# A change to a kernel

A Trainium2 kernel in Tile. Each change is traced through the code before it is run; then its result is given, and at the end why.

## The inputs

From the reference program:

~~~python
D_MODEL = 1024
BATCH = 1
SEQ = 512
DEPTH = 2
CHUNK = 64
Q_BLOCK = 128
D_MIX = D_MODEL
SSD_WIDTH = D_MIX // 2
SSD_HEAD_DIM = 64
SSD_HEADS = SSD_WIDTH // SSD_HEAD_DIM
SSD_GROUPS = 2
SSD_HPG = SSD_HEADS // SSD_GROUPS
SSD_STATE = 128
SSD_CONV = 4
SSD_CONV_DIM = SSD_WIDTH + 2 * SSD_GROUPS * SSD_STATE
SSD_IN = SSD_WIDTH + SSD_CONV_DIM + SSD_HEADS
FOX_WIDTH = D_MIX // 4
FOX_HEAD_DIM = 64
FOX_HEADS = FOX_WIDTH // FOX_HEAD_DIM
FOX_IN = 3 * FOX_WIDTH + FOX_HEADS
SCONV_WIDTH = D_MIX - SSD_WIDTH - FOX_WIDTH
SCONV_K = 3
SCONV_IN = 3 * SCONV_WIDTH
D_IN_PROJ = SSD_IN + FOX_IN + SCONV_IN
D_FF = 2816
ALPHA = (2 * DEPTH) ** 0.25
BETA = (8 * DEPTH) ** -0.25
LN_EPS = 1e-5
RMS_EPS = 1e-5
N_SUB = 3
kernel_name = "hybrid_ssd_fox_shortconv_macaron_deepnorm_adaln"
_first_inputs = setup_inputs
_narrow_inputs = setup_inputs
~~~

The reference program's inputs, by name, type and shape:

~~~text
x: float32 [1, 512, 1024]
c: float32 [1, 1024]
ln_in_g: float32 [1024]
ln_in_b: float32 [1024]
ada_w: float32 [2, 1024, 9216]
ada_b: float32 [2, 9216]
ffn1_w_in: float32 [2, 1024, 5632]
ffn1_w_out: float32 [2, 2816, 1024]
mix_w_in: float32 [2, 1024, 3084]
mix_w_out: float32 [2, 1024, 1024]
ssd_conv_w: float32 [2, 4, 1024]
ssd_conv_b: float32 [2, 1024]
ssd_dt_bias: float32 [2, 8]
ssd_a_log: float32 [2, 8]
ssd_d: float32 [2, 8]
ssd_norm_g: float32 [2, 512]
fox_f_bias: float32 [2, 4]
sconv_w: float32 [2, 3, 256]
ffn2_w_in: float32 [2, 1024, 5632]
ffn2_w_out: float32 [2, 2816, 1024]
ln_g: float32 [2, 3, 1024]
ln_b: float32 [2, 3, 1024]
~~~

## The kernel

This version passes the check below. Parts that the changes do not touch are left out, as marked.

~~~python
from contextlib import ExitStack
import concourse.bass as bass
import concourse.tile as tile
from concourse import mybir
from concourse._compat import with_exitstack
from concourse.masks import make_identity
F32 = mybir.dt.float32
F32R = mybir.dt.float32r
BF16 = mybir.dt.bfloat16
AF = mybir.ActivationFunctionType
ALU = mybir.AluOpType
AX = mybir.AxisListType
P = 128
D = 1024
T = 512
NT = T // P
KD = D // P
DFF = 2816
NPAIR = DFF // 256
DEPTH = 2
ALPHA = (2 * DEPTH) ** 0.25
LN_EPS = 1e-5
RMS_EPS = 1e-5
NEG = -1.0e30
NLONG = 26
NTMP = 7
NW = 7
LAG = 3
WSZ = 1072
C_Z, C_XS, C_B, C_C, C_DT = 0, 512, 1024, 1280, 1536
C_Q, C_K, C_V, C_F = 1544, 1800, 2056, 2312
C_SB, C_SC, C_SX = 2316, 2572, 2828
class InOrder:
    def __init__(self, tc, eng):
        self.tc, self.eng, self.prev, self.on = tc, eng, None, False
    def __getattr__(self, name):
        f = getattr(self.eng, name)
        def call(*a, **k):
            ins = f(*a, **k)
            if self.on:
                if self.prev is not None:
                    issue_after(self.tc, ins, self.prev)
                self.prev = ins
            return ins
        return call
def issue_after(tc, ins, prev):
    tc.add_manual_dep(ins.ins, prev.ins.name,
                      mybir.DependencyInfo(mybir.DependencyClass.NoSync, mybir.DependencyReason.DATA),
                      reason="issue order")
@with_exitstack
def trunk(ctx, tc, x, c, ln_in_g, ln_in_b, ada_w, ada_b, ffn1_w_in, ffn1_w_out,
# ... lines 52 to 54 left out
    nc = tc.nc
    pool, sp = nc.gpsimd, nc.sync
    pe, dve, act = (InOrder(tc, e) for e in (nc.tensor, nc.vector, nc.scalar))
    const = ctx.enter_context(tc.tile_pool(name="const", bufs=1))
    rawp = ctx.enter_context(tc.tile_pool(name="rawp", bufs=2))
    adap = ctx.enter_context(tc.tile_pool(name="adap", bufs=2))
    whp = ctx.enter_context(tc.tile_pool(name="whp", bufs=NW))
    wlp = ctx.enter_context(tc.tile_pool(name="wlp", bufs=NW))
    lp = ctx.enter_context(tc.tile_pool(name="lp", bufs=NLONG))
    tp = ctx.enter_context(tc.tile_pool(name="tp", bufs=NTMP))
    hp = ctx.enter_context(tc.tile_pool(name="hp", bufs=1))
    sm = ctx.enter_context(tc.tile_pool(name="sm", bufs=3))
    psa = ctx.enter_context(tc.tile_pool(name="psa", bufs=4, space=bass.MemoryType.PSUM))
    psb = ctx.enter_context(tc.tile_pool(name="psb", bufs=4, space=bass.MemoryType.PSUM))
    def pa(shape, name):
        return psa.tile(shape, F32, tag="a", name=name)
    def pb(shape, name):
        return psb.tile(shape, F32, tag="b", name=name)
    def slot(shape, dt, name):
        return lp.tile(shape, dt, tag="s", name=name)
    def tmp(shape, name, dt=F32):
        return tp.tile(shape, dt, tag="t", name=name)
    def mm3(ps, lh, ll, rh, rl, first, last):
        pe.matmul(ps, ll, rh, start=first, stop=False)
        pe.matmul(ps, lh, rl, start=False, stop=False)
        pe.matmul(ps, lh, rh, start=False, stop=last)
    def after(ins, prev):
        if prev is not None:
            issue_after(tc, ins, prev)
    ident = const.tile([P, P], F32, name="ident")
    make_identity(nc, ident)
    ones = const.tile([P, P], F32, name="ones")
    pool.memset(ones, 1.0)
    mhalf = const.tile([P, 2], F32, name="mhalf")
    pool.memset(mhalf, -0.5)
    cT = const.tile([P, KD], F32, name="cT")
    xt = [const.tile([P, D], F32, name=f"x{t}") for t in range(NT)]
    def load_x(t):
        sp.dma_start(xt[t], x[0, t * P:(t + 1) * P, :])
    R_CW, R_CB, R_SW, NROW = 72, 104, 112, 118
    vT = [const.tile([P, NROW], F32, name=f"vT{l}") for l in range(DEPTH)]
    lnT = const.tile([P, 96], F32, name="lnT")
    firstT = const.tile([P, 32], F32, name="firstT")
    def rows_v(l):
        rows = slot([NROW, P], F32, f"rows{l}")
        act.dma_start(rows[0:72, :], ada_b[l].rearrange("(r p) -> r p", p=P))
        act.dma_start(rows[R_CW:R_CB, :], ssd_conv_w[l].rearrange("k (c p) -> (k c) p", p=P))
        act.dma_start(rows[R_CB:R_SW, :], ssd_conv_b[l].rearrange("(c p) -> c p", p=P))
        act.dma_start(rows[R_SW:NROW, :], sconv_w[l].rearrange("k (c p) -> (k c) p", p=P))
        return rows
    def rows_ln():
        rows = slot([96, P], F32, "rowsl")
        act.dma_start(rows[0:48, :], ln_g.rearrange("l j (r p) -> (l j r) p", p=P))
        act.dma_start(rows[48:96, :], ln_b.rearrange("l j (r p) -> (l j r) p", p=P))
        return rows
    def rows_first():
        rows = slot([32, P], F32, "rowsf")
        sp.dma_start(rows[0:16, :], ada_b[0, 0:2 * D].rearrange("(r p) -> r p", p=P))
        sp.dma_start(rows[16:24, :], ln_in_g.rearrange("(r p) -> r p", p=P))
        sp.dma_start(rows[24:32, :], ln_in_b.rearrange("(r p) -> r p", p=P))
        return rows
    def columns(dst, rows):
        n = rows.shape[0]
        ps = pb([P, n], f"pv_{dst.tensor.name}")
        pe.transpose(ps, rows, ident[0:n, 0:n])
        dve.tensor_copy(dst, ps)
    identb = const.tile([P, P], BF16, name="identb")
    onesr = const.tile([P, P], F32R, name="onesr")
    upper = const.tile([P, P], F32, name="upper")
    slowr = const.tile([P, P], F32R, name="slowr")
    slow = const.tile([P, P], F32, name="slow")
    selr = const.tile([100, 4, P], F32R, name="selr")
    negmb = const.tile([P, P], BF16, name="negmb")
    sgn12 = const.tile([P, 12], F32, name="sgn12")
    def masks():
        dve.tensor_copy(identb, ident)
        dve.tensor_copy(onesr, ones)
        pool.affine_select(upper, ones, pattern=[[1, P]], compare_op=ALU.is_ge, fill=0.0,
                           base=0, channel_multiplier=-1)
        pool.affine_select(slow, ones, pattern=[[-1, P]], compare_op=ALU.is_gt, fill=0.0,
                           base=0, channel_multiplier=1)
        dve.tensor_copy(slowr, slow)
        negm = tmp([P, P], "negm")
        pool.memset(negm, 0.0)
        dve.tensor_copy(selr, negm[0:100, 0:4].unsqueeze(2).to_broadcast([100, 4, P]))
        for o in (0, 32, 64, 96):
            dve.tensor_copy(selr[o:o + 4], ident[o:o + 4, o:o + 4].unsqueeze(2).to_broadcast([4, 4, P]))
        pool.affine_select(negm, negm, pattern=[[-1, P]], compare_op=ALU.is_ge, fill=NEG,
                           base=0, channel_multiplier=1)
        dve.tensor_copy(negmb, negm)
        pool.memset(sgn12[:, 0:4], -1.0)
        pool.memset(sgn12[:, 4:12], 1.0)
    bias12, na12, dbc = [], [], []
    def small_loads(l):
        b = const.tile([P, 12], F32, name=f"bias12{l}")
        sp.dma_start(b[:, 0:4], fox_f_bias[l].partition_broadcast(P))
        sp.dma_start(b[:, 4:12], ssd_dt_bias[l].partition_broadcast(P))
        bias12.append(b)
        na = const.tile([P, 12], F32, name=f"na12{l}")
        sp.dma_start(na[:, 4:12], ssd_a_log[l].partition_broadcast(P))
        pool.memset(na[:, 0:4], -1.0)
        na12.append(na)
        d = const.tile([P, 8], F32, name=f"dbc{l}")
        sp.dma_start(d, ssd_d[l].partition_broadcast(P))
        dbc.append(d)
    gates = {}
    aff = {}
    modA = [None] * 7
    modB = [None] * 7
    ln_done = [None]
    def ada_acc(l, col):
        w = ada_w[l].rearrange("(p k) f -> p k f", k=KD)
        acc = [slot([P, 512], F32, f"acc{l}_{col}_{h}") for h in range(2)]
        for k in range(KD):
            raw = adap.tile([P, D], F32, tag="ra", name=f"ra{l}_{col}_{k}")
            sp.dma_start(raw, w[:, k, col:col + D])
            for h in range(2):
                rk = raw[:, h * 512:(h + 1) * 512]
                if k == 0:
                    after(dve.tensor_scalar(acc[h], rk, cT[:, 0:1], None, op0=ALU.mult), ln_done[0])
                else:
                    dve.scalar_tensor_tensor(acc[h], rk, cT[:, k:k + 1], acc[h],
                                             op0=ALU.mult, op1=ALU.add)
            yield acc
        for _ in range(LAG):
            yield acc
    def new_mod(s):
        modA[s] = const.tile([P, KD], F32, name=f"modA{s}")
        modB[s] = const.tile([P, KD], F32, name=f"modB{s}")
    def mod_finish(s, a, b, psc, pss):
        l, j = divmod(s, 3)
        if s == 0:
            shift, scale, g, be = (firstT[:, r + a:r + b] for r in (0, 8, 16, 24))
        else:
            r = j * 24
            shift, scale = vT[l][:, r + a:r + b], vT[l][:, r + 8 + a:r + 8 + b]
            r = 8 * (s - 1)
            g, be = lnT[:, r + a:r + b], lnT[:, 48 + r + a:48 + r + b]
        sc, sh = modA[s][:, a:b], modB[s][:, a:b]
        mt = sm.tile([P, KD], F32, tag="mtmp", name="mtmp")[:, a:b]
        dve.scalar_tensor_tensor(sc, psc, 1.0, scale, op0=ALU.add, op1=ALU.add)
        dve.tensor_tensor(sh, pss, shift, ALU.add)
        dve.tensor_tensor(mt, sc, be, ALU.mult)
        dve.tensor_tensor(sh, sh, mt, ALU.add)
        dve.tensor_tensor(sc, sc, g, ALU.mult)
    def ada_ss(s):
# ... lines 201 to 203 left out
        for which in (1, 0):
            acc = None
            for acc in ada_acc(l, (j * 3 + which) * D):
                yield
            ps = pb([P, KD], f"pm{s}_{which}")
            for k in range(KD):
                pe.matmul(ps[:, k:k + 1], acc[k // 4][:, (k % 4) * P:(k % 4 + 1) * P], ones[:, 0:1],
                          start=True, stop=True)
            if which == 1:
                sc = sm.tile([P, KD], F32, tag="sc", name="sc", bufs=2)
# ... lines 214 to 217 left out
    FIRST = ((0, 4), (4, 2), (6, 2))
    def ada_first(part):
        w = ada_w[0].rearrange("(p k) f -> p k f", k=KD)
        kk, nk = FIRST[part]
        n = nk * P
        raws = []
        for which, pl, tag in ((1, whp, "wh"), (0, wlp, "wl")):
            c0 = which * D + kk * P
            for k in range(0, KD, 2):
                if part == 0:
                    raw = pl.tile([P, 2, n], F32, tag=tag, name=f"rf{part}_{which}_{k}")
# ... lines 229 to 233 left out
    def sum_first(part, raws):
        n = FIRST[part][1] * P
        acc = [None, None]
        for which in (1, 0):
            r = raws[(1 - which) * KD:(2 - which) * KD]
            a = acc[which] = tmp([P, n], f"af{part}_{which}")
            for k in range(KD):
                if k == 0:
                    dve.tensor_scalar(a, r[0], cT[:, 0:1], None, op0=ALU.mult)
                else:
                    dve.scalar_tensor_tensor(a, r[k], cT[:, k:k + 1], a, op0=ALU.mult, op1=ALU.add)
                yield acc
    def mod_first(part, acc):
        kk, nk = FIRST[part]
        ps = pb([P, 2, nk], f"pmf{part}")
        for which in (1, 0):
            for j in range(nk):
                pe.matmul(ps[:, which, j:j + 1], acc[which][:, j * P:(j + 1) * P], ones[:, 0:1],
                          start=True, stop=True)
        return lambda: mod_finish(0, kk, kk + nk, ps[:, 1], ps[:, 0])
    def ada_gate(s):
        l, j = divmod(s, 3)
        col = (j * 3 + 2) * D
        gate = [slot([P, 512], F32, f"gate{s}_{h}") for h in range(2)]
        for h in range(2):
            sp.dma_start(gate[h], ada_b[l, col + h * 512:col + h * 512 + 512].partition_broadcast(P))
        acc = None
        for acc in ada_acc(l, col):
            yield
        for h in range(2):
            hi, lo = tmp([P, 512], "gh", F32R), tmp([P, 512], "gl", F32R)
            act.activation(hi, acc[h], AF.Copy)
            dve.tensor_tensor(lo, acc[h], hi.bitcast(F32), ALU.subtract)
            yield
            ps = pb([P, 512], f"pg{s}_{h}")
            pe.matmul(ps, onesr, hi, start=True, stop=False)
            pe.matmul(ps, onesr, lo, start=False, stop=True)
            dve.tensor_tensor(gate[h], ps, gate[h], ALU.add)
        gates[s] = gate
    def ln_vectors(s):
        g, b = (ln_in_g, ln_in_b) if s == 0 else (ln_g[(s - 1) // 3, (s - 1) % 3], ln_b[(s - 1) // 3, (s - 1) % 3])
        for n, v in (("g", g), ("b", b)):
            for h in range(2):
                a = slot([P, 512], F32, f"ln{n}{s}_{h}")
                act.dma_start(a, v[h * 512:(h + 1) * 512].partition_broadcast(P))
                aff[s, n, h] = a
    pending = []
    credit = [0.0, 0.0]
    def begin(*gens):
        pending.extend(gens)
        credit[0] = 0.0
        credit[1] = len(pending) and 2.6 if len(gens) > 2 else 1.5
    def tick():
        credit[0] += credit[1]
        while pending and credit[0] >= 1:
            try:
                next(pending[0])
                credit[0] -= 1
            except StopIteration:
                pending.pop(0)
    def drain():
        while pending:
            try:
                next(pending[0])
            except StopIteration:
                pending.pop(0)
    def load(w, c0, r0, k, n, name):
        raw = rawp.tile([P, 2048], F32, tag="raw", name="r" + name)
        v = raw[:, :k * n].rearrange("p (k f) -> p k f", f=n)
        sp.dma_start(v, w[r0:r0 + k * P, c0:c0 + n].rearrange("(k p) f -> p k f", p=P))
        return v
    last = [None]
    def split(v, name):
        a, b = v.shape[1], v.shape[2]
        wh = whp.tile([P, WSZ], F32R, tag="wh", name="h" + name)[:, :a * b].rearrange("p (a b) -> p a b", b=b)
        wl = wlp.tile([P, WSZ], F32R, tag="wl", name="l" + name)[:, :a * b].rearrange("p (a b) -> p a b", b=b)
        after(act.activation(wh, v, AF.Copy), last[0])
        dve.tensor_tensor(wl, v, wh.bitcast(F32), ALU.subtract)
        return wh, wl
    def cols_unit(w, c0, name):
        v = load(w, c0, 0, KD, 256, name)
        return [split(v[:, :, j * P:(j + 1) * P], f"{name}_{j}") for j in range(2)]
    def rows_unit(w, r0, c0, nk, name):
        v = load(w, c0, r0, nk, 512, name)
        return [split(v[:, 2 * j:2 * j + 2, :], f"{name}_{j}") for j in range(nk // 2)]
    hT = [None, None]
    def new_hT(s):
        hT[0] = hp.tile([P, KD, T], F32R, tag="hh", name=f"hh{s}")
        hT[1] = hp.tile([P, KD, T], F32R, tag="hl", name=f"hl{s}")
    def ln_stat(t, h, st):
        dve.bn_stats(st[:, h, :], xt[t][:, h * 512:(h + 1) * 512])
    def new_st(t):
        return sm.tile([P, 2, 6], F32, tag=f"st{t}", name=f"st{t}", bufs=1)
    def ln_mr(st):
        mv = sm.tile([P, 2], F32, tag="mv", name="mv")
        dve.bn_aggr(mv, st)
        ve = sm.tile([P, 1], F32, tag="ve", name="ve")
        dve.tensor_scalar(ve, mv[:, 1:2], LN_EPS, None, op0=ALU.add)
        rs = sm.tile([P, 1], F32, tag="rs", name="rs")
        pool.tensor_tensor(rs, ve, mhalf[:, 0:1], ALU.pow)
        return mv[:, 0:1], rs
    def finish(t, st):
        mu, rs = ln_mr(st)
        for h in range(2):
            hs = slice(h * 512, (h + 1) * 512)
            xh = xt[t][:, hs]
            dve.scalar_tensor_tensor(xh, xh, mu, aff[6, "g", h], op0=ALU.subtract, op1=ALU.mult)
            dve.scalar_tensor_tensor(xh, xh, rs, aff[6, "b", h], op0=ALU.mult, op1=ALU.add)
            sp.dma_start(out[0, t * P:(t + 1) * P, hs], xh)
    def ln_norm(t, st):
        mu, rs = ln_mr(st)
        dve.tensor_scalar(xt[t], xt[t], mu, rs, op0=ALU.subtract, op1=ALU.mult)
    def modulate(s, t, qq=(0, 1)):
        ts = slice(t * P, (t + 1) * P)
        for q in qq:
            qs = slice(q * 4, q * 4 + 4)
            ps = pb([P, 4, P], f"ptr{s}_{t}_{q}")
            for k in range(4):
                kk = q * 4 + k
                pe.transpose(ps[:, k, :], xt[t][:, kk * P:(kk + 1) * P], ident)
            hf = tmp([P, 4, P], f"hf{s}_{t}_{q}")
            for k in range(4):
                kk = q * 4 + k
                act.activation(hf[:, k, :], ps[:, k, :], AF.Identity,
                               scale=modA[s][:, kk:kk + 1], bias=modB[s][:, kk:kk + 1])
            act.activation(hT[0][:, qs, ts], hf, AF.Copy)
            ln_done[0] = dve.tensor_tensor(hT[1][:, qs, ts], hf, hT[0][:, qs, ts].bitcast(F32), ALU.subtract)
    def transpose_first(kk):
        ps = pb([P, T], f"ptr0_{kk}")
        for t in range(NT):
            pe.transpose(ps[:, t * P:(t + 1) * P], xt[t][:, kk * P:(kk + 1) * P], ident)
        return ps
    def modulate_first(kk, ps):
        hf = tmp([P, T], f"hf0_{kk}")
        act.activation(hf, ps, AF.Identity, scale=modA[0][:, kk:kk + 1], bias=modB[0][:, kk:kk + 1])
        act_last[0] = act.activation(hT[0][:, kk, :], hf, AF.Copy)
        yield
        ln_done[0] = dve.tensor_tensor(hT[1][:, kk, :], hf, hT[0][:, kk, :].bitcast(F32), ALU.subtract)
    act_last = [None]
    st0 = [new_st(t) for t in range(NT)]
    def ln_in(t):
        ln_stat(t, 0, st0[t])
        yield
        ln_stat(t, 1, st0[t])
        mu, rs = ln_mr(st0[t])
        yield
        nb = sm.tile([P, 1], F32, tag="nb", name="nb")
        dve.scalar_tensor_tensor(nb, mu, -1.0, rs, op0=ALU.mult, op1=ALU.mult)
        act.activation(xt[t], xt[t], AF.Identity, scale=rs, bias=nb)
        yield
    def start():
# ... lines 385 to 401 left out
        def go(part, n):
            for _ in range(n):
                acc[part] = next(sums[part])
        units, banks, trs = [[], [], []], [], {}
        def lo(which, j):
            units[which].append(split(v[which][:, :, j * P:(j + 1) * P], f"{("i0_0_0", "i0_0_1", "i0_1_0")[which]}_{j}"))
        def mod(kk, *between):
            m = modulate_first(kk, trs[kk])
            next(m)
            for f in between:
                f()
            for _ in m:
                pass
        def products(k, whiches=(0, 1)):
            for which in whiches:
                for j in range(2):
                    wh, wl = units[which][j]
                    mm3(banks[which][j], wh[:, k, :], wl[:, k, :],
                        hT[0][:, k, :], hT[1][:, k, :], k == 0, k == KD - 1)
        def transposes(*kks):
            for kk in kks:
                trs[kk] = transpose_first(kk)
# ... lines 424 to 478 left out
        products(7)
        for e in (pe, dve, act):
            e.on = False
        last[0] = act_last[0]
        return banks, units[2]
    def x_affine(s, eng):
        ln_vectors(s)
        for t in range(NT):
            for h in range(2):
                xh = xt[t][:, h * 512:(h + 1) * 512]
                eng.tensor_tensor(xh, xh, aff[s, "g", h], ALU.mult)
                eng.tensor_tensor(xh, xh, aff[s, "b", h], ALU.add)
    def fold(s, ps, t, h, first, half):
        hs = slice(h * 512, (h + 1) * 512)
        gy = tmp([P, 512], "gy")
        if half:
            dve.scalar_tensor_tensor(gy, ps, 0.5, gates[s][h], op0=ALU.mult, op1=ALU.mult)
        else:
            dve.tensor_tensor(gy, ps, gates[s][h], ALU.mult)
        if first:
            dve.scalar_tensor_tensor(xt[t][:, hs], xt[t][:, hs], ALPHA, gy,
                                     op0=ALU.mult, op1=ALU.add)
        else:
            dve.tensor_tensor(xt[t][:, hs], xt[t][:, hs], gy, ALU.add)
    def by_token(ah, al):
        return lambda t: (ah[:, t * P:(t + 1) * P], al[:, t * P:(t + 1) * P])
    def ffn(s, w_in, w_out):
        for gi, grp in enumerate((range(0, 6), range(6, NPAIR))):
            acts = []
            for jp in grp:
                units, banks = [], []
                for which in range(2):
                    if s > 0 or jp > 0:
                        units.append(next_unit if (s, jp, which) == (0, 1, 0) else cols_unit(w_in, which * DFF + jp * 256, f"i{s}_{jp}_{which}"))
                        banks.append([pa([P, T], f"pf{s}_{jp}_{which}_{j}") for j in range(2)])
                    tick()
# ... lines 515 to 520 left out
                for (ka, kb, a, b, j, which) in order:
                    wh, wl = units[which][j]
                    for k in range(ka, kb):
                        mm3(banks[which][j][:, a:b], wh[:, k, :], wl[:, k, :],
                            hT[0][:, k, a:b], hT[1][:, k, a:b], k == 0, k == KD - 1)
                for j in range(2):
                    sg = tmp([P, T], "sg")
                    act.activation(sg, banks[0][j], AF.Silu)
                    af = tmp([P, T], "af")
                    dve.tensor_tensor(af, sg, banks[1][j], ALU.mult)
                    ah = slot([P, T], F32R, f"ah{s}_{jp}_{j}")
                    al = slot([P, T], F32R, f"al{s}_{jp}_{j}")
                    act.activation(ah, af, AF.Copy)
                    dve.tensor_tensor(al, af, ah.bitcast(F32), ALU.subtract)
                    acts.append(by_token(ah, al))
                if jp == 1:
                    x_affine(s, pool)
                    if s == 0:
                        masks()
                        rows = [(vT[0], rows_v(0)), (vT[1], rows_v(1)), (lnT, rows_ln())]
                        small_loads(0)
                        small_loads(1)
                if s == 0 and jp == 3:
                    for r in rows:
                        columns(*r)
            last = gi == 1
            if last:
                if s == 5:
                    ln_vectors(6)
            out_proj(s, w_out, grp[0] * 256, acts, True, not last, last)
    def out_proj(s, w_out, r0, acts, half, first, last):
        n = len(acts)
        st = [new_st(t) for t in range(NT)] if last else None
        if last and s < 5:
            new_hT(s + 1)
        for h in range(2):
            ws = []
            for a in range(0, n, 4):
                for wh, wl in rows_unit(w_out, r0 + a * P, h * 512, min(4, n - a), f"o{s}_{r0}_{h}_{a}"):
                    ws += [(wh[:, k, :], wl[:, k, :]) for k in range(2)]
                tick()
            banks = [(pa, pb)[h]([P, 512], f"po{s}_{r0}_{h}_{t}") for t in range(NT)]
            def go(ks, t):
                for k in ks:
                    mm3(banks[t], *acts[k](t), *ws[k], k == 0, k == n - 1)
            nhead = n if not (last and h == 1) else max(0, n - 10)
            for k in range(nhead):
                for t in range(NT):
                    go((k,), t)
            for t in range(NT):
                go(range(nhead, n), t)
                fold(s, banks[t], t, h, first, half)
# ... lines 573 to 583 left out
            if last and h == 1 and s < 5:
                modulate(s + 1, NT - 1)
    def mixer(s, l):
        w_in, w_out = mix_w_in[l], mix_w_out[l]
        def feat(c0, name, epi, halves=False):
            us = cols_unit(w_in, c0, name)
            banks = [pa([P, T], f"pj{name}_{j}") for j in range(2)]
            for (a, b) in (((0, 256), (256, 512)) if halves else ((0, 512),)):
                for j in range(2):
                    wh, wl = us[j]
                    for k in range(KD):
                        mm3(banks[j][:, a:b], wh[:, k, :], wl[:, k, :],
                            hT[0][:, k, a:b], hT[1][:, k, a:b], k == 0, k == KD - 1)
            for j in range(2):
                epi(j, banks[j])
        v_l = vT[l]
        def conv_silu(ci, dst):
            def epi(j, ps):
                cc = ci + j
                w = lambda k: v_l[:, R_CW + k * 8 + cc:R_CW + k * 8 + cc + 1]
                acc = slot([P, T], F32, f"cv{s}_{cc}")
                act.activation(acc, ps, AF.Identity, scale=w(3), bias=v_l[:, R_CB + cc:R_CB + cc + 1])
                for sh in (1, 2, 3):
                    dve.scalar_tensor_tensor(acc[:, sh:], ps[:, :T - sh], w(3 - sh), acc[:, sh:],
                                             op0=ALU.mult, op1=ALU.add)
                silus.append(act.activation(acc, acc, AF.Silu))
                dst[cc] = acc
            return epi
        xbc = {}
        silus = []
        v0 = sm.tile([P, NT, 12], F32, tag="v0", name="v0", bufs=1)
        us = []
        for u in range(2):
            raw = rawp.tile([P, 2048], F32, tag="raw", name=f"rm{s}v{u}")
            v = raw[:, 0:4 * 268].rearrange("p (k f) -> p k f", f=268)
            rs = slice(u * 512, (u + 1) * 512)
            sp.dma_start(v[:, :, 0:260], w_in[rs, C_V:C_V + 260].rearrange("(k p) f -> p k f", p=P))
            sp.dma_start(v[:, :, 260:268], w_in[rs, C_DT:C_DT + 8].rearrange("(k p) f -> p k f", p=P))
            us.append(split(v, f"m{s}v{u}"))
        vv = []
        for t in range(NT):
            ts = slice(t * P, (t + 1) * P)
            ps = pa([P, 268], f"pv{s}_{t}")
            for k in range(KD):
                wh, wl = us[k // 4]
                mm3(ps, hT[0][:, k, ts], hT[1][:, k, ts], wh[:, k % 4, :], wl[:, k % 4, :],
                    k == 0, k == KD - 1)
            dve.tensor_tensor(v0[:, t, :], ps[:, 256:268], bias12[l], ALU.add)
            if t % 2 == 0:
                vv.append(slot([P, 2, 256], F32, f"v{s}_{t}"))
            act.activation(vv[-1][:, t % 2, :], ps[:, 0:256], AF.Copy)
        feat(C_B, f"m{s}b", conv_silu(4, xbc), halves=True)
        feat(C_C, f"m{s}c", conv_silu(6, xbc), halves=True)
        x_affine(s, pool)
        feat(C_XS, f"m{s}x0", conv_silu(0, xbc))
        feat(C_XS + 256, f"m{s}x1", conv_silu(2, xbc))
        btok = []
        for tt in range(2):
            ps = pb([P, 2, 2, P], f"pbt{s}_{tt}")
            for t in range(2):
                for g in range(2):
                    o = (2 * tt + t) * P
                    pe.transpose(ps[:, t, g, :], xbc[4 + g][:, o:o + P], ident)
            b = slot([P, 2, 2, P], F32, f"btok{s}_{tt}")
            act.activation(b, ps, AF.Copy)
            btok.append(b)
        def s48(name):
            return sm.tile([P, NT, 12], F32, tag=name, name=name, bufs=1)
        def b48(v):
            return v[:, None, :].to_broadcast([P, NT, 12])
        av, ee, zz, z2, pp_, dt = (s48(n) for n in ("av", "ee", "zz", "z2", "ppl", "dt"))
        dve.tensor_tensor(v0, v0, b48(sgn12), ALU.mult)
        dve.scalar_tensor_tensor(av, v0, -1.0, v0, op0=ALU.mult, op1=ALU.max)
        ei = act.activation(ee, av, AF.Exp, scale=-1.0)
        for si in silus:
            after(ei, si)
        after(act.activation(na12[l][:, 4:12], na12[l][:, 4:12], AF.Exp), ei)
        dve.tensor_scalar(na12[l][:, 4:12], na12[l][:, 4:12], -1.0, None, op0=ALU.mult)
        dve.tensor_scalar(av, ee, 2.0, None, op0=ALU.add)
        dve.reciprocal(av, av)
        dve.tensor_tensor(zz, ee, av, ALU.mult)
        dve.tensor_tensor(z2, zz, zz, ALU.mult)
        dve.tensor_scalar(pp_, z2, 1.0 / 17, None, op0=ALU.mult)
        for m in (15, 13, 11, 9, 7, 5, 3):
            dve.scalar_tensor_tensor(pp_, pp_, 1.0 / m, z2, op0=ALU.add, op1=ALU.mult)
        dve.scalar_tensor_tensor(pp_, pp_, 1.0, zz, op0=ALU.add, op1=ALU.mult)
        dve.tensor_scalar(v0, v0, 0.0, None, op0=ALU.max)
        dve.scalar_tensor_tensor(dt, pp_, 2.0, v0, op0=ALU.mult, op1=ALU.add)
        a12 = s48("a12")
        dve.tensor_tensor(a12, dt, b48(na12[l]), ALU.mult)
        dt8 = dt[:, :, 4:12]
        ah, al = s48("a12h"), s48("a12l")
        dve.tensor_copy(ah.bitcast(F32R), a12)
        dve.tensor_tensor(al.bitcast(F32R), a12, ah, ALU.subtract)
        psc = pb([P, 3, NT, 8], f"pcs{s}")
        for i, m in enumerate((upper, ones, slow)):
            pe.matmul(psc[:, i], m, a12[:, :, 4:12], start=True, stop=True)
        edec = sm.tile([P, 3, NT, 8], F32, tag="edec", name="edec", bufs=1)
        act.activation(edec, psc, AF.Exp)
        psf = pb([P, NT, 4], f"pcf{s}")
        pe.matmul(psf, upper, a12[:, :, 0:4], start=True, stop=False)
        for j in range(1, NT):
            pe.matmul(psf[:, j:, :], ones, a12[:, 0:NT - j, 0:4], start=False, stop=j == NT - 1)
        cf = tmp([P, NT, 100], "cf")
        pool.memset(cf, 0.0)
        for o in (0, 32, 64, 96):
            dve.tensor_scalar(cf[:, :, o:o + 4], psf, -1.0, None, op0=ALU.mult)
        psr = pb([100, T], f"pcr{s}")
        for t in range(NT):
            pe.transpose(psr[:, t * P:(t + 1) * P], cf[:, t, :], ident)
        ncf = slot([100, T], F32R, "ncf")
        dve.tensor_copy(ncf, psr)
        for o in (32, 96):
            dve.tensor_tensor(ncf[o:o + 4], psr[o:o + 4], ncf[o:o + 4].bitcast(F32), ALU.subtract)
        xdt, xd = [], []
        for t in range(NT):
            ts = slice(t * P, (t + 1) * P)
            ps = pb([P, 8, 64], f"pxt{s}_{t}")
            for cc in range(4):
                pe.transpose(ps[:, 2 * cc:2 * cc + 2, :], xbc[cc][:, ts], ident)
            if t % 2 == 0:
                xp = adap.tile([P, 2, 8, 64], F32, tag="ra", name=f"xdt{s}_{t}")
            a = xp[:, t % 2]
            b = slot([P, 8, 64], F32, f"xd{s}_{t}")
            dve.tensor_tensor(a, ps, dt8[:, t, :].unsqueeze(2).to_broadcast([P, 8, 64]), ALU.mult)
            dve.tensor_tensor(b, ps, dbc[l].unsqueeze(2).to_broadcast([P, 8, 64]), ALU.mult)
            xdt.append(a)
            xd.append(b)
        zs = []
        def z_proj():
            ws = []
            for u in range(2):
                for wh, wl in rows_unit(w_in, u * 512, C_Z, 4, f"m{s}z{u}"):
                    ws += [(wh[:, k, :], wl[:, k, :]) for k in range(2)]
            banks = [pa([P, 512], f"pz{s}_{t}") for t in range(NT)]
            for t in range(NT):
                ts = slice(t * P, (t + 1) * P)
                for k in range(KD):
                    mm3(banks[t], hT[0][:, k, ts], hT[1][:, k, ts], *ws[k], k == 0, k == KD - 1)
            for t in range(NT):
                z = slot([P, 512], F32, f"zs{s}_{t}")
                act.activation(z, banks[t], AF.Tanh, scale=0.5)
                dve.scalar_tensor_tensor(z, z, 1.0, banks[t], op0=ALU.add, op1=ALU.mult)
                zs.append(z)
        state = []
        yT = []
        ngb_t = slot([P, 512], F32, f"ngb{s}")
        sp.dma_start(ngb_t, ssd_norm_g[l].partition_broadcast(P))
        ms = [None] * NT
        def ssd_decay(i):
            ts = slice(i * P, (i + 1) * P)
            pcb = pb([P, 2, P], f"pbc{s}_{i}")
            for g in range(2):
                pe.matmul(pcb[:, g, :], xbc[4 + g][:, ts], xbc[6 + g][:, ts], start=True, stop=True)
            cbm = tmp([P, 2, P], "cbm")
            dve.tensor_tensor(cbm, pcb, upper[:, None, :].to_broadcast([P, 2, P]), ALU.mult)
            ms[i] = []
            for g in range(2):
                pd = pb([P, 4, P], f"pd{s}_{i}_{g}")
                for n, src in enumerate((ah, al)):
                    am = tmp([P, 4, P], f"am{s}_{i}_{g}_{n}", F32R)
                    pool.tensor_tensor(am, src[:, i, 4 + 4 * g:8 + 4 * g].unsqueeze(2).to_broadcast([P, 4, P]),
                                       upper[:, None, :].to_broadcast([P, 4, P]), ALU.mult)
                    pe.matmul(pd, slowr, am, start=n == 0, stop=n == 1)
                m = tmp([P, 4, P], f"m{s}_{i}_{g}")
                act.activation(m, pd, AF.Exp)
                dve.tensor_tensor(m, m, cbm[:, g:g + 1, :].to_broadcast([P, 4, P]), ALU.mult)
                ms[i].append(m)
        def ssd_state(i):
            xw = tmp([P, 8, 64], f"xw{s}_{i}")
            dve.tensor_tensor(xw, xdt[i], edec[:, 2, i, :].unsqueeze(2).to_broadcast([P, 8, 64]), ALU.mult)
            pss = pb([P, 8, 64], f"pss{s}_{i}")
            for g in range(2):
                pe.matmul(pss[:, 4 * g:4 * g + 4, :], btok[i // 2][:, i % 2, g, :],
                          xw[:, 4 * g:4 * g + 4, :], start=True, stop=True)
            snew = slot([P, 8, 64], F32, f"st{s}_{i}")
            if i == 0:
                act.activation(snew, pss, AF.Copy)
            else:
                dve.tensor_tensor(snew, state[i - 1], edec[:, 1, i, :].unsqueeze(2).to_broadcast([P, 8, 64]),
                                  ALU.mult)
                dve.tensor_tensor(snew, snew, pss, ALU.add)
            state.append(snew)
        def ssd_y(i):
            ts = slice(i * P, (i + 1) * P)
            psy = pb([P, 8, 64], f"py{s}_{i}")
            for h in range(8):
                pe.matmul(psy[:, h, :], ms[i][h // 4][:, h % 4, :], xdt[i][:, h, :], start=True, stop=True)
            dve.tensor_tensor(xd[i], xd[i], psy, ALU.add)
            if i > 0:
                pso = pb([P, 8, 64], f"pyo{s}_{i}")
                for g in range(2):
                    pe.matmul(pso[:, 4 * g:4 * g + 4, :], xbc[6 + g][:, ts],
                              state[i - 1][:, 4 * g:4 * g + 4, :], start=True, stop=True)
                yo = tmp([P, 8, 64], f"yo{s}_{i}")
                dve.tensor_tensor(yo, pso, edec[:, 0, i, :].unsqueeze(2).to_broadcast([P, 8, 64]), ALU.mult)
                dve.tensor_tensor(xd[i], xd[i], yo, ALU.add)
        def ssd_out(i):
            y = xd[i].rearrange("p h d -> p (h d)")
            dve.tensor_tensor(y, y, zs[i], ALU.mult)
            ss = sm.tile([P, 2], F32, tag="ss", name="ss")
            sq = tmp([P, 512], "sq")
            for g in range(2):
                act.activation(sq[:, g * 256:(g + 1) * 256], y[:, g * 256:(g + 1) * 256], AF.Square,
                               scale=0.5, accum_out=ss[:, g:g + 1])
            dve.tensor_scalar(ss, ss, 1.0 / 256, RMS_EPS, op0=ALU.mult, op1=ALU.add)
            rs = sm.tile([P, 2], F32, tag="rs2", name="rs2")
            pool.tensor_tensor(rs, ss, mhalf, ALU.pow)
            for g in range(2):
                gs = slice(g * 256, (g + 1) * 256)
                dve.scalar_tensor_tensor(y[:, gs], y[:, gs], rs[:, g:g + 1], ngb_t[:, gs],
                                         op0=ALU.mult, op1=ALU.mult)
            ps = pb([P, 4, P], f"pyt{s}_{i}")
            for cc in range(4):
                pe.transpose(ps[:, cc, :], y[:, cc * P:(cc + 1) * P], ident)
            yf = tmp([P, 4, P], "yf")
            act.activation(yf, ps, AF.Copy, scale=0.5)
            yh = slot([P, 4, P], F32R, f"yh{s}_{i}")
            yl = slot([P, 4, P], F32R, f"yl{s}_{i}")
            act.activation(yh, yf, AF.Copy)
            dve.tensor_tensor(yl, yf, yh.bitcast(F32), ALU.subtract)
            yT.append((yh, yl))
        qT, kT = [], []
        def q_epi(j, ps):
            q = slot([P, T], F32, f"q{s}_{j}")
            act.activation(q, ps, AF.Copy, scale=0.125)
            qT.append(q)
        def k_epi(j, ps):
            k = slot([P, T], F32, f"k{s}_{j}")
            act.activation(k, ps, AF.Copy)
            kT.append(k)
        fT = []
        def attn(i):
# ... lines 817 to 819 left out
            def scores(h):
# ... lines 821 to 826 left out
                mx = sm.tile([P, 1], F32, tag="mx", name="mx")
# ... lines 828 to 830 left out
                sum_ = sm.tile([P, 1], F32, tag="sme", name="sme")
# ... lines 832 to 835 left out
            def values(h):
                pr, o = h // 2, (h % 2) * 64
                ps = pb([P, NT, P], f"pPT{s}_{i}_{h}")
                for j in range(i + 1):
                    pe.transpose(ps[:, j, :], probs[h][:, j * P:(j + 1) * P], ident)
                ptt = tmp([P, NT, P], "ptt")
                act.activation(ptt[:, :i + 1, :], ps[:, :i + 1, :], AF.Copy)
                for j in range(i + 1):
                    pe.matmul(pso[o:o + 64, pr, :], vv[j // 2][:, j % 2, h * 64:(h + 1) * 64],
                              ptt[:, j, :], start=j == 0, stop=j == i)
# ... lines 846 to 856 left out
        def c_epi(j, ps):
            t_ = slot([P, T], F32, f"sc{s}_{j}")
            act.activation(t_, ps, AF.Copy)
            cS.append(t_)
        def x_epi(j, ps):
            u = cS[j]
            dve.tensor_tensor(u, ps, u, ALU.mult)
            w = lambda k: v_l[:, R_SW + 2 * k + j:R_SW + 2 * k + j + 1]
            a = slot([P, T], F32, f"su{s}_{j}")
            dve.tensor_scalar(a, u, w(2), None, op0=ALU.mult)
            for sh in (1, 2):
                dve.scalar_tensor_tensor(a[:, sh:], u[:, :T - sh], w(2 - sh), a[:, sh:],
                                         op0=ALU.mult, op1=ALU.add)
            uS.append(a)
        def b_epi(j, ps):
            a = uS[j]
            dve.tensor_tensor(a, ps, a, ALU.mult)
            gh = slot([P, T], F32R, f"gh{s}_{j}")
            gl = slot([P, T], F32R, f"gl{s}_{j}")
            act.activation(gh, a, AF.Copy)
            dve.tensor_tensor(gl, a, gh.bitcast(F32), ALU.subtract)
            gT.append((gh, gl))
# ... lines 879 to 918 left out
_INS = ['x', 'c', 'ln_in_g', 'ln_in_b', 'ada_w', 'ada_b', 'ffn1_w_in', 'ffn1_w_out',
# ... lines 920 to 922 left out
_OUTS = [((1, 512, 1024), 'float32')]
def kernel(**inputs):
# ... lines 925 to 931 left out
    for name in _INS:
        a = _np.ascontiguousarray(inputs[name])
        arrays[f"in_{name}_dram"] = a
        args.append(nc.dram_tensor(f"in_{name}_dram", a.shape, _mybir.dt.from_np(a.dtype), kind="ExternalInput").ap())
    for i, (shape, dtype) in enumerate(_OUTS):
        dt = _mybir.dt.from_np(_np.dtype(dtype))
        args.append(nc.dram_tensor(f"out_{i}_dram", shape, dt, kind="ExternalOutput").ap())
# ... lines 939 to 944 left out
~~~

## The check

Each version is built for the chip and then run in the instruction-level simulator with its race detector on. The run must end, and the outputs must be finite and agree with the reference within bounds. A version can fail by a data race, a semaphore race, a deadlock, NaN or inf, wrong values, a read of memory that it has not written, or a refusal by the build. The simulator fills memory that was never written with NaN and refuses most reads of bytes that still belong to an earlier tile. Tile gives a tile its slot at its first write; tiles of one tag take their slots in the order in which the code first writes them, while other ready work may be reordered; a deadlock over slots is found when the kernel is built.

## Change 1, to the kernel above

~~~diff
--- before.py
+++ after.py
@@ -22,7 +22,7 @@
 LN_EPS = 1e-5
 RMS_EPS = 1e-5
 NEG = -1.0e30
-NLONG = 26
+NLONG = 24
 NTMP = 7
 NW = 7
 LAG = 3
@@ -152,6 +152,10 @@
         bias12.append(b)
         na = const.tile([P, 12], F32, name=f"na12{l}")
         sp.dma_start(na[:, 4:12], ssd_a_log[l].partition_broadcast(P))
+        e = act.activation(na[:, 4:12], na[:, 4:12], AF.Exp)
+        after(e, act_last[0])
+        act_last[0] = e
+        dve.tensor_scalar(na[:, 4:12], na[:, 4:12], -1.0, None, op0=ALU.mult)
         pool.memset(na[:, 0:4], -1.0)
         na12.append(na)
         d = const.tile([P, 8], F32, name=f"dbc{l}")
@@ -303,19 +307,19 @@
         sp.dma_start(v, w[r0:r0 + k * P, c0:c0 + n].rearrange("(k p) f -> p k f", p=P))
         return v
     last = [None]
-    def split(v, name):
+    def split(v, name, prev=None):
         a, b = v.shape[1], v.shape[2]
         wh = whp.tile([P, WSZ], F32R, tag="wh", name="h" + name)[:, :a * b].rearrange("p (a b) -> p a b", b=b)
         wl = wlp.tile([P, WSZ], F32R, tag="wl", name="l" + name)[:, :a * b].rearrange("p (a b) -> p a b", b=b)
         after(act.activation(wh, v, AF.Copy), last[0])
-        dve.tensor_tensor(wl, v, wh.bitcast(F32), ALU.subtract)
+        after(dve.tensor_tensor(wl, v, wh.bitcast(F32), ALU.subtract), prev)
         return wh, wl
     def cols_unit(w, c0, name):
         v = load(w, c0, 0, KD, 256, name)
         return [split(v[:, :, j * P:(j + 1) * P], f"{name}_{j}") for j in range(2)]
-    def rows_unit(w, r0, c0, nk, name):
+    def rows_unit(w, r0, c0, nk, name, prev=None):
         v = load(w, c0, r0, nk, 512, name)
-        return [split(v[:, 2 * j:2 * j + 2, :], f"{name}_{j}") for j in range(nk // 2)]
+        return [split(v[:, 2 * j:2 * j + 2, :], f"{name}_{j}", prev) for j in range(nk // 2)]
     hT = [None, None]
     def new_hT(s):
         hT[0] = hp.tile([P, KD, T], F32R, tag="hh", name=f"hh{s}")
@@ -530,7 +534,7 @@
                     dve.tensor_tensor(af, sg, banks[1][j], ALU.mult)
                     ah = slot([P, T], F32R, f"ah{s}_{jp}_{j}")
                     al = slot([P, T], F32R, f"al{s}_{jp}_{j}")
-                    act.activation(ah, af, AF.Copy)
+                    act_last[0] = act.activation(ah, af, AF.Copy)
                     dve.tensor_tensor(al, af, ah.bitcast(F32), ALU.subtract)
                     acts.append(by_token(ah, al))
                 if jp == 1:
@@ -607,6 +611,7 @@
                     dve.scalar_tensor_tensor(acc[:, sh:], ps[:, :T - sh], w(3 - sh), acc[:, sh:],
                                              op0=ALU.mult, op1=ALU.add)
                 silus.append(act.activation(acc, acc, AF.Silu))
+                after(silus[-1], exp_done)
                 dst[cc] = acc
             return epi
         xbc = {}
@@ -632,6 +637,50 @@
             if t % 2 == 0:
                 vv.append(slot([P, 2, 256], F32, f"v{s}_{t}"))
             act.activation(vv[-1][:, t % 2, :], ps[:, 0:256], AF.Copy)
+        def s48(name):
+            return sm.tile([P, NT, 12], F32, tag=name, name=name, bufs=1)
+        def b48(v):
+            return v[:, None, :].to_broadcast([P, NT, 12])
+        av, ee, zz, z2, pp_, dt = (s48(n) for n in ("av", "ee", "zz", "z2", "ppl", "dt"))
+        dve.tensor_tensor(v0, v0, b48(sgn12), ALU.mult)
+        dve.scalar_tensor_tensor(av, v0, -1.0, v0, op0=ALU.mult, op1=ALU.max)
+        act.activation(ee, av, AF.Exp, scale=-1.0)
+        dve.tensor_scalar(av, ee, 2.0, None, op0=ALU.add)
+        dve.reciprocal(av, av)
+        dve.tensor_tensor(zz, ee, av, ALU.mult)
+        dve.tensor_tensor(z2, zz, zz, ALU.mult)
+        dve.tensor_scalar(pp_, z2, 1.0 / 17, None, op0=ALU.mult)
+        for m in (15, 13, 11, 9, 7, 5, 3):
+            dve.scalar_tensor_tensor(pp_, pp_, 1.0 / m, z2, op0=ALU.add, op1=ALU.mult)
+        dve.scalar_tensor_tensor(pp_, pp_, 1.0, zz, op0=ALU.add, op1=ALU.mult)
+        dve.tensor_scalar(v0, v0, 0.0, None, op0=ALU.max)
+        dve.scalar_tensor_tensor(dt, pp_, 2.0, v0, op0=ALU.mult, op1=ALU.add)
+        a12 = s48("a12")
+        dve.tensor_tensor(a12, dt, b48(na12[l]), ALU.mult)
+        dt8 = dt[:, :, 4:12]
+        ah, al = s48("a12h"), s48("a12l")
+        dve.tensor_copy(ah.bitcast(F32R), a12)
+        a_done = dve.tensor_tensor(al.bitcast(F32R), a12, ah, ALU.subtract)
+        psc = pb([P, 3, NT, 8], f"pcs{s}")
+        for i, m in enumerate((upper, ones, slow)):
+            pe.matmul(psc[:, i], m, a12[:, :, 4:12], start=True, stop=True)
+        edec = sm.tile([P, 3, NT, 8], F32, tag="edec", name="edec", bufs=1)
+        exp_done = act.activation(edec, psc, AF.Exp)
+        psf = pb([P, NT, 4], f"pcf{s}")
+        pe.matmul(psf, upper, a12[:, :, 0:4], start=True, stop=False)
+        for j in range(1, NT):
+            pe.matmul(psf[:, j:, :], ones, a12[:, 0:NT - j, 0:4], start=False, stop=j == NT - 1)
+        cf = tmp([P, NT, 100], "cf")
+        pool.memset(cf, 0.0)
+        for o in (0, 32, 64, 96):
+            dve.tensor_scalar(cf[:, :, o:o + 4], psf, -1.0, None, op0=ALU.mult)
+        psr = pb([100, T], f"pcr{s}")
+        for t in range(NT):
+            pe.transpose(psr[:, t * P:(t + 1) * P], cf[:, t, :], ident)
+        ncf = slot([100, T], F32R, "ncf")
+        dve.tensor_copy(ncf, psr)
+        for o in (32, 96):
+            dve.tensor_tensor(ncf[o:o + 4], psr[o:o + 4], ncf[o:o + 4].bitcast(F32), ALU.subtract)
         feat(C_B, f"m{s}b", conv_silu(4, xbc), halves=True)
         feat(C_C, f"m{s}c", conv_silu(6, xbc), halves=True)
         x_affine(s, pool)
@@ -647,54 +696,6 @@
             b = slot([P, 2, 2, P], F32, f"btok{s}_{tt}")
             act.activation(b, ps, AF.Copy)
             btok.append(b)
-        def s48(name):
-            return sm.tile([P, NT, 12], F32, tag=name, name=name, bufs=1)
-        def b48(v):
-            return v[:, None, :].to_broadcast([P, NT, 12])
-        av, ee, zz, z2, pp_, dt = (s48(n) for n in ("av", "ee", "zz", "z2", "ppl", "dt"))
-        dve.tensor_tensor(v0, v0, b48(sgn12), ALU.mult)
-        dve.scalar_tensor_tensor(av, v0, -1.0, v0, op0=ALU.mult, op1=ALU.max)
-        ei = act.activation(ee, av, AF.Exp, scale=-1.0)
-        for si in silus:
-            after(ei, si)
-        after(act.activation(na12[l][:, 4:12], na12[l][:, 4:12], AF.Exp), ei)
-        dve.tensor_scalar(na12[l][:, 4:12], na12[l][:, 4:12], -1.0, None, op0=ALU.mult)
-        dve.tensor_scalar(av, ee, 2.0, None, op0=ALU.add)
-        dve.reciprocal(av, av)
-        dve.tensor_tensor(zz, ee, av, ALU.mult)
-        dve.tensor_tensor(z2, zz, zz, ALU.mult)
-        dve.tensor_scalar(pp_, z2, 1.0 / 17, None, op0=ALU.mult)
-        for m in (15, 13, 11, 9, 7, 5, 3):
-            dve.scalar_tensor_tensor(pp_, pp_, 1.0 / m, z2, op0=ALU.add, op1=ALU.mult)
-        dve.scalar_tensor_tensor(pp_, pp_, 1.0, zz, op0=ALU.add, op1=ALU.mult)
-        dve.tensor_scalar(v0, v0, 0.0, None, op0=ALU.max)
-        dve.scalar_tensor_tensor(dt, pp_, 2.0, v0, op0=ALU.mult, op1=ALU.add)
-        a12 = s48("a12")
-        dve.tensor_tensor(a12, dt, b48(na12[l]), ALU.mult)
-        dt8 = dt[:, :, 4:12]
-        ah, al = s48("a12h"), s48("a12l")
-        dve.tensor_copy(ah.bitcast(F32R), a12)
-        dve.tensor_tensor(al.bitcast(F32R), a12, ah, ALU.subtract)
-        psc = pb([P, 3, NT, 8], f"pcs{s}")
-        for i, m in enumerate((upper, ones, slow)):
-            pe.matmul(psc[:, i], m, a12[:, :, 4:12], start=True, stop=True)
-        edec = sm.tile([P, 3, NT, 8], F32, tag="edec", name="edec", bufs=1)
-        act.activation(edec, psc, AF.Exp)
-        psf = pb([P, NT, 4], f"pcf{s}")
-        pe.matmul(psf, upper, a12[:, :, 0:4], start=True, stop=False)
-        for j in range(1, NT):
-            pe.matmul(psf[:, j:, :], ones, a12[:, 0:NT - j, 0:4], start=False, stop=j == NT - 1)
-        cf = tmp([P, NT, 100], "cf")
-        pool.memset(cf, 0.0)
-        for o in (0, 32, 64, 96):
-            dve.tensor_scalar(cf[:, :, o:o + 4], psf, -1.0, None, op0=ALU.mult)
-        psr = pb([100, T], f"pcr{s}")
-        for t in range(NT):
-            pe.transpose(psr[:, t * P:(t + 1) * P], cf[:, t, :], ident)
-        ncf = slot([100, T], F32R, "ncf")
-        dve.tensor_copy(ncf, psr)
-        for o in (32, 96):
-            dve.tensor_tensor(ncf[o:o + 4], psr[o:o + 4], ncf[o:o + 4].bitcast(F32), ALU.subtract)
         xdt, xd = [], []
         for t in range(NT):
             ts = slice(t * P, (t + 1) * P)
@@ -713,7 +714,7 @@
         def z_proj():
             ws = []
             for u in range(2):
-                for wh, wl in rows_unit(w_in, u * 512, C_Z, 4, f"m{s}z{u}"):
+                for wh, wl in rows_unit(w_in, u * 512, C_Z, 4, f"m{s}z{u}", a_done):
                     ws += [(wh[:, k, :], wl[:, k, :]) for k in range(2)]
             banks = [pa([P, 512], f"pz{s}_{t}") for t in range(NT)]
             for t in range(NT):
@@ -746,7 +747,10 @@
                                        upper[:, None, :].to_broadcast([P, 4, P]), ALU.mult)
                     pe.matmul(pd, slowr, am, start=n == 0, stop=n == 1)
                 m = tmp([P, 4, P], f"m{s}_{i}_{g}")
-                act.activation(m, pd, AF.Exp)
+                ei = act.activation(m, pd, AF.Exp)
+                if i == 0:
+                    for si in silus:
+                        after(ei, si)
                 dve.tensor_tensor(m, m, cbm[:, g:g + 1, :].to_broadcast([P, 4, P]), ALU.mult)
                 ms[i].append(m)
         def ssd_state(i):
~~~

### Trace

**Step 1. The diff in order.**
- `NLONG = 24`: pool `lp`, tag `s`, loses two slots.
- `small_loads`: `na[:, 4:12]` gets an Exp on ACT and a multiply by -1.0 on DVE; `act_last[0]` is chained.
- `split`, `rows_unit`: optional `prev`, an edge on the DVE subtract.
- `ffn`: `act_last[0]` records each `ah` copy.
- `conv_silu`: each Silu is placed after `exp_done`.
- `mixer`: the dt, decay and `ncf` block moves ahead of the first `feat`; its in-mixer Exp and negation of `na12` go, and so do the edges from `silus` to `ei`.
- `z_proj`: passes `a_done`.
- `ssd_decay`: for `i == 0` the Exp of `pd` follows every Silu.

**Step 2. Space.** A slot of `s` holds at most 512 four-byte values, 2048 B per partition. The pool falls from 53248 B to 49152 B. No tile is added, so no space limit can be newly met.

**Step 3. Who writes `na12` before the mixer reads it?** For l = 0: `sp.dma_start(na[:, 4:12], ...)`, then `act.activation(na[:, 4:12], na[:, 4:12], AF.Exp)`, then DVE multiplies by -1.0, and `pool.memset(na[:, 0:4], -1.0)` fills the other four columns. The eight and four columns are disjoint and cover all 12. The names are separate const tiles `na120` and `na121`. Each layer gets one Exp and one negation: the old pair in `mixer` is deleted, so neither is applied twice. `a12 = dt * na12[l]` therefore sees the same -exp(a_log). Tile orders DMA, ACT, DVE and the later read by tracked accesses. The in-place fp32 operands in SBUF are legal on ACT and DVE.

**Step 4. Is `act_last` bound and on the right engine?** `small_loads` is only called in `ffn` at `s == 0`, `jp == 1`, after `act_last = [None]` was executed. The value then is the copy into `ah` for j = 1, an ACT instruction. The edge `after(e, act_last[0])` stays on ACT and points backwards. The second call chains on the first `e`. `last[0] = act_last[0]` was copied in `start`, so later changes do not alter `split`'s edge. `ffn`'s local `last` does not shadow `act_last`.

**Step 5. Are the moved block's inputs written?** `v0[:, t, :]` is written for t = 0..3 in the loop directly above. `sgn12`, `upper`, `slow` and `ident` come from earlier. `s48` and `b48` move with the block. The block reads no `xbc` and no `btok`. `cf` is cleared whole by `pool.memset(cf, 0.0)` before the four column groups are written, so the transposes read no unwritten bytes. `ncf[o:o+4]` at 32 and 96 is written by the full copy first.

**Step 6. Are the names overwritten before use?** Between the block and its readers run `feat`, `x_affine` and the `btok` loop. `feat` has its own `us` and `banks`; the `btok` loop rebinds `ps`, `t`, `g`, `o`, `b`. None is `ah`, `al`, `dt8`, `edec`, `ncf`, `exp_done` or `a_done`. `ssd_decay` reads mixer's `ah, al`, and in `ssd_decay` both `ei` and `m` are local.

**Step 7. PSUM.** `psc`, `psf`, `psr` still come in that order from `b`, four banks. `psc` holds 96 fp32 columns, in one bank; three matmuls each with `start=True` write disjoint columns and nothing accumulates, so clearing the bits does no harm, as the Trainium skill's page on PSUM says of bits against data. `psf` opens with one `start=True` over all 16 columns and adds with `start=False`; no other group shares its bank, since live tiles get their own. These banks free through `edec`, `cf` and `ncf`, none of which waits for `feat`.

**Step 8. Do the new edges close a cycle?** `exp_done` needs `psc`, `a12`, `dt`, `ee`, `v0`, that is the V matmuls. The Silus need `feat` outputs and now `exp_done`: backwards only. The `pa` banks of `feat` free after the Identity and the three DVE products, before the Silu, so `feat` is not blocked by it. `ssd_decay(0)` reads `xbc[4..7]`, and its definition follows all four `feat` calls, so `silus` has eight entries; the edge points backwards. `a_done` precedes `z_proj`'s subtract, both DVE. No edge points forward. Dropping the edge from the Silus to `ei` loses only a grouping: `ee` reads `av`, not a Silu result.

**Step 9. Does 24 slots deadlock in the feed-forward?** Group `range(0, 6)` makes 6 × 2 × 2 = 24 tiles `ah`, `al`. `gates[s]` holds 2 more until the second group's fold. In code order these make 26, which equals the old constant. With 24, gates plus eleven pairs fill the pool, and `ah`, `al` of act 11 wait.

What can free a slot? `out_proj` with h = 1 is the last reader of acts 0..10. Its banks are `pb`, while h = 0 uses `pa`. For h = 0 each of the six weight tiles serves two acts; the products of k = 0..10 can run and free five tiles, and `NW = 7`. Thus h = 1 weight tiles load, and its k = 0 products on all four tokens need neither act 11 nor a fold. They release act 0, two slots, exactly what act 11 needs. Ready PE work may be reordered, so this is a way out rather than a cycle.

**Step 10. Can an ada generator spoil that way out?** Its `pm` bank would have to come before `po` h = 1 in tag `b` while its `acc` comes after act 11 in tag `s`. Such an `acc` would also have waited with 26 slots, because 24 + 2 is full there too; the cycle would be the same, so the change does not create it. An `acc` begun before pair jp = 5 meets 2 + 20 + 2 = 24: it fits, and its DVE sums and `pm` need no act.

**Step 11. The last group and `ln_vectors(6)`.** At s = 5: 20 acts + 2 gates + 4 vectors = 26. Two vectors wait for slots to free. The acts free after token 3's h = 1 products, which need no vector; only `finish` does. No cycle.

**Step 12. The mixer's slots.** `ncf` now comes before the eight `cv` tiles: 2 `vv` + 1 + 8 + 2 `btok` = 13, and 17 with `xd`; gates bring 19. `cv` 0..3 free with the `xdt` loop. Then 13 + `ngb` + 4 `zs` = 18, plus states, gates, q and k, near 24 depending on the order in the call sequence, which is left out. That stays the open point.

**Step 13. Weighing.** Values and orderings close: the riskiest moved access is `a12`'s read of `na12[l]`, closed by the Exp and negation in `small_loads`. The remaining risk is slots of tag `s` at 24, where every printed chain has a release not behind the waiter. The forecast is a pass, with a slot deadlock as the alternative.

Verdict before the run: it passes the check (chance of passing: 75 in 100).

### Result

The version passed the check.

## Why change 1 passed

A near version deadlocked:

~~~text
DeadlockException: Deadlock detected!
Tile ah0_10_1_2646 (needed by I-2648, InstActivation from kernel.py::39) is waiting for a slot of tag 's' of pool 'lp' (bufs=22); all of that tag's slots are held by ah0_10_0_2638, ah0_6_0_2018, ah0_6_1_2026, ah0_7_0_2170, ah0_7_1_2178, ah0_8_0_2331, ah0_8_1_2339, ah0_9_0_2487, ah0_9_1_2495, al0_10_0_2639, al0_6_0_2019, al0_6_1_2027, al0_7_0_2171, al0_7_1_2179, al0_8_0_2332, al0_8_1_2340, al0_9_0_2488, al0_9_1_2496, gate0_0_520, gate0_1_521, gate1_0_1460, gate1_1_1461.
[cut]
~~~

From that version to this one:

~~~diff
--- before.py
+++ after.py
@@ -23,5 +23,5 @@
 RMS_EPS = 1e-5
 NEG = -1.0e30
-NLONG = 22
+NLONG = 24
 NTMP = 7
 NW = 7
~~~

The change could most easily break at `NLONG = 24`, when sub-block 0 fills its second group. `NPAIR` is 2816 // 256 = 11, so `range(6, NPAIR)` holds five pairs. Each has two `ah` and two `al` tiles, 20 in all. `gate0` and `gate1` add two each: 24, exactly the new pool.

The near version differs only in `NLONG = 22`. Its message lists 22 holders: 16 `ah`/`al` tiles of pairs 6 to 9, `ah0_10_0`, `al0_10_0`, and four gate tiles. `ah0_10_1` waits, and its `al` partner would come next, so two slots are missing.

The second group's last half is poor at releasing early. With n = 10, `max(0, n - 10)` is 0, so `go(range(nhead, n), t)` takes token 0 through all ten acts before token 1 starts. In code order, the missing act therefore precedes the final read of act 0. That this is what closed the cycle is likely; the cut message does not show it.

The rule comes from the check and the message: a tile waits until a slot of its tag is released. The moved decay block keeps its values because Exp and the -1.0 multiply run once per layer in `small_loads`.

On a chip. No chip run of this version is shown, and a pass in the simulator leaves that open.

The trace in hindsight. The forecast was right, but the trace reached the pass without its tightest count. Steps 3, 5 and 8 close the moved arithmetic and the new edges. Step 9 counts only the first group, with "2 more" for gates; the message shows `gate0` and `gate1` held together in the second, making 20 + 4 = 24. Step 10's "2 + 20 + 2 = 24" counts the accumulator of `ada_ss`, whose bank is `pm`; an `ada_gate` generator holds gate and accumulator, giving 26; whether that coincides is not printed. Step 11 examines the last group only at s = 5, where its 26 is right. Step 12 rested on the left-out call sequence and omits the four vectors of `x_affine`. Step 13's "every printed chain has a release not behind the waiter" was not shown for the second group at s = 0: there, in code order, the release comes behind the last act, and the count of 24 is what lets that act in. The pass settles its slot doubt for this build.

To carry over. When a tag's slot count is lowered, count its live tiles in every group, including gates prefetched for the next sub-block, and check whether the consumer's loop order can release a slot before the last producer gets one.
